# A change to a kernel

A Trainium2 kernel in Tile. Each change is traced through the code before it is run; then its result is given, and at the end why.

## The inputs

From the reference program:

~~~python
D_MODEL = 1024
BATCH = 1
SEQ = 1024
DEPTH = 1
GRID_W = 64
CTX_LEN = 256
MLSTM_HEADS = 4
MLSTM_DH = 128
MLSTM_W = MLSTM_HEADS * MLSTM_DH
MLSTM_CHUNK = 64
QK_CONV = 3
N_GATES = 4 * MLSTM_HEADS
ATTN_HEADS = 8
KV_HEADS = 2
ATTN_DH = 64
ATTN_W = ATTN_HEADS * ATTN_DH
KV_W = KV_HEADS * ATTN_DH
GQA_GROUP = ATTN_HEADS // KV_HEADS
WINDOW = 128
ATTN_BLOCK = 128
ROPE_BASE = 10000.0
ROPE_AXIS_PAIRS = ATTN_DH // 4
MIX_W = MLSTM_W + ATTN_W
IN_SPLITS = (2 * MLSTM_W, 3 * MLSTM_W, 4 * MLSTM_W, 4 * MLSTM_W + N_GATES,
             4 * MLSTM_W + N_GATES + ATTN_W, 4 * MLSTM_W + N_GATES + ATTN_W + KV_W)
IN_COLS = 4 * MLSTM_W + N_GATES + ATTN_W + 2 * KV_W
D_FF = 2816
FFN_CONV = 3
EPS = 1e-6
POOL_WINDOWS = (2, 4, 8, 16)
POOL_GROUP = D_MODEL // 8
POOL_WIDTH = len(POOL_WINDOWS) * POOL_GROUP
DIL_PAIRS = ((128, 1), (512, 4), (2048, 16))
DIL_HEADS_PER_GROUP = 4
DIL_HEADS = len(DIL_PAIRS) * DIL_HEADS_PER_GROUP
DIL_HEAD_DIM = 64
REL_BUCKETS = 32
def setup_inputs(seed=0):
    out = dict(first_inputs(seed))
    for name, value in second_inputs(seed + 1).items():
        if name != "x":
            out[name + "_2"] = value
    return out
def setup_inputs(seed=0):
    import zlib
    import numpy as np
    out = dict(_drawn_inputs(seed))
    spreads = {}
    factors = {'ctx': 2.746,
     'norm_mix': 8.0,
     'norm_ffn': 7.132,
     'qk_conv_b': 64.0,
     'mlstm_norm': 8.0,
     'attn_sink': 8.0,
     'ffn_conv_b': 8.0,
     'attn_norm_g_2': 4.157,
     'pool_scale_2': 6.547,
     's5_a_re_2': 64.0,
     's5_a_im_2': 28.352,
     's5_log_dt_2': 30.144,
     's5_b_re_2': 40.448,
     's5_b_im_2': 39.688,
     's5_c_re_2': 40.776,
     's5_c_im_2': 39.776,
     'ffn_norm_g_2': 13.094,
     'final_norm_g_2': 8.019,
     'rel_bias_2': 3.092}
    for name, (base, spread) in spreads.items():
        noise = np.random.default_rng([zlib.crc32(name.encode()), seed]).standard_normal(out[name].shape)
        drawn = base * np.exp(spread * noise) if base else spread * noise
        out[name] = jnp.asarray(drawn.astype(out[name].dtype))
    for name, factor in factors.items():
        out[name] = (out[name] * factor).astype(out[name].dtype)
    return out
~~~

## The kernel

This version passes the check below. Parts that the changes do not touch are left out, as marked.

~~~python
import math
from contextlib import ExitStack
import numpy as np
import concourse.bass as bass
import concourse.tile as tile
from concourse import mybir
F32 = mybir.dt.float32
F32R = mybir.dt.float32r
BF16 = mybir.dt.bfloat16
AF = mybir.ActivationFunctionType
ALU = mybir.AluOpType
AX = mybir.AxisListType
PSUM = bass.MemoryType.PSUM
DRAM = bass.MemoryType.DRAM
P = 128
D = 1024
T = 1024
HT = 512
KC = D // P
SLOT = 8 * 129
NCTX = 256
# ... lines 22 to 25 left out
NF = 22
DOWN = (4, 4, 4, 4, 2, 4)
# ... lines 28 to 86 left out
def dil_tables():
# ... lines 88 to 108 left out
    for p in range(32):
        h, nb = p // 8, p % 8
# ... lines 111 to 113 left out
def layout(i):
    A = {}
# ... lines 116 to 123 left out
    W = 512
# ... lines 125 to 166 left out
    w2 = i["w_in_2"][0]
# ... lines 168 to 193 left out
    row = 0
# ... lines 195 to 221 left out
class Kern:
    def __init__(self, ctx, tc, A, OUT, dbg):
        self.ctx, self.tc, self.nc, self.A, self.OUT, self.dbg = ctx, tc, tc.nc, A, OUT, dbg
# ... lines 225 to 227 left out
        self.wp = pool("wp", 2)
        self.s4 = pool("s4", 31)
# ... lines 230 to 234 left out
    def nm(self, s):
        self.n += 1
        return f"{s}_{self.n}"
    def big(self, name="t", dt=F32):
        return self.slot(name, dt)[:, 0:T]
    def slot(self, name="t", dt=F32):
        return self.s4.tile([P, SLOT], dt, tag="s4", name=self.nm(name))
    def small(self, w, name="c", bufs=None):
        return self.sm.tile([P, w], F32, tag=f"sm{w}", name=self.nm(name), bufs=bufs or 4)
    def pmm(self, turn=None):
        i, self.turn = (self.turn, 1 - self.turn) if turn is None else (turn, self.turn)
        return self.mm.tile([P, T], F32, tag=f"mm{i}", name=self.nm("mm"))
    def pax(self, w=512):
        return self.ax.tile([P, w], F32, tag="ax", name=self.nm("ax"))
# ... lines 249 to 254 left out
    def fill(self, fp, bufs=1, turn=None, raw=False):
        if self.todo:
# ... lines 257 to 261 left out
            self.gd[b, m] = self.spill("gd", g)
    def setup(self):
        self.gd, self.raw, self.todo = {}, set(), [(b, m) for b in range(4) for m in range(KC)]
        nc, cp, A = self.nc, self.cp, self.A
# ... lines 266 to 287 left out
    def split_w(self, w, to=None):
        n = w.shape[-1]
        if to is not None:
# ... lines 291 to 293 left out
        hi = self.wp.tile([P, HT], F32R, tag="wh", name=self.nm("wh"), bufs=4)[:, :n]
        lo = self.wp.tile([P, HT], F32R, tag="wl", name=self.nm("wl"), bufs=4)[:, :n]
        self.split(w, hi, lo)
        return [[t[:, c : c + P] for c in range(0, n, P)] for t in (hi, lo)]
    def gemm(self, hi, lo, targets, first=True, last=True, k0=0, **kw):
        nc = self.nc
        n = len(targets[0][1])
        for k in range(n):
            wh, wl = hi[k0 + k], lo[k0 + k]
            s = first and k == 0
            e = last and k == n - 1
            for ps, xh, xl in targets:
                nc.tensor.matmul(ps, lhsT=wh, rhs=xh[k], start=s, stop=False, **kw)
            for ps, xh, xl in targets:
                nc.tensor.matmul(ps, lhsT=wh, rhs=xl[k], start=False, stop=False, **kw)
            for ps, xh, xl in targets:
                nc.tensor.matmul(ps, lhsT=wl, rhs=xh[k], start=False, stop=e, **kw)
# ... lines 311 to 320 left out
    def split(self, src, hi, lo, scale=None):
        nc = self.nc
        if scale is None:
            first = nc.scalar.activation(hi, src, AF.Copy)
            nc.vector.tensor_tensor(lo, src, hi.bitcast(F32), ALU.subtract)
        else:
            first = nc.scalar.activation(hi, src, AF.Copy, scale=scale)
            nc.vector.scalar_tensor_tensor(lo, src, scale, hi.bitcast(F32), ALU.mult, ALU.subtract)
        return first
    def rsqrt(self, y, v, w):
# ... lines 331 to 338 left out
        for _ in range(3):
            nc.vector.tensor_tensor(t, y, y, ALU.mult)
            nc.vector.tensor_tensor(t, t, hv, ALU.mult)
            last = nc.vector.scalar_tensor_tensor(y, t, 1.5, y, ALU.add, ALU.mult)
        return last
    def sumsq(self, acc, x, first, g=None, eng=None):
        nc = self.nc
        kw = {} if g is None else {"scale": g}
        if first:
            return nc.scalar.activation(acc, x, AF.Square, **kw), None
        sq = self.big("sq")[:, : x.shape[-1]]
        a = nc.scalar.activation(sq, x, AF.Square, **kw)
        return a, (eng or nc.vector).tensor_tensor(acc, acc, sq, ALU.add)
    def colsum(self, acc):
        nc = self.nc
        nb = acc.shape[-1] // P
        ps = self.pax(2 * nb)
        for b in range(nb):
            nc.tensor.matmul(ps[:, 2 * b : 2 * b + 2], lhsT=acc[:, b * P : (b + 1) * P], rhs=self.ones[:, 0:2], start=True, stop=True)
        return ps[:, 0 : 2 * nb : 2]
    def bcast(self, out, y):
        nc = self.nc
        nb = out.shape[-1] // P
        ps = self.pax()
# ... lines 363 to 368 stand in the diff
        self.nc.vector.tensor_scalar(v, self.colsum(acc), 1.0 / D, EPS, ALU.mult, ALU.add)
        self.lastr = self.rsqrt(y, v, nb)
        return y
    def rstd(self, out, acc):
        nb = out.shape[-1] // P
# ... lines 374 to 381 stand in the diff
        v, t, y = self.small(2 * nb, "v"), self.small(nb, "t"), self.small(2 * nb, "y")
        cg = self.colsum(accg)
        nc.vector.tensor_scalar(v[:, :nb], self.colsum(acc), 1.0 / D, EPS, ALU.mult, ALU.add)
        nc.vector.reciprocal(t, v[:, :nb])
        nc.vector.tensor_tensor(t, cg, t, ALU.mult)
        nc.vector.tensor_scalar(v[:, nb:], t, 1.0 / D, EPS, ALU.mult, ALU.add)
        self.rsqrt(y, v, 2 * nb)
        r1, r2 = y[:, :nb], y[:, nb:]
        nc.vector.tensor_tensor(r2, r2, r1, ALU.mult)
        self.bcast(out2, r2)
        self.bcast(out1, r1)
    def norm_split(self, x, r, g, s, hi, lo, eng=None, low=None):
# ... lines 394 to 396 left out
        if s is None:
            nc.vector.scalar_tensor_tensor(t, x, g, r, ALU.mult, ALU.mult)
        else:
            nc.vector.scalar_tensor_tensor(t, x, g, r, ALU.mult, ALU.mult)
            nc.scalar.activation(hi, t, AF.Identity, bias=s)
            nc.vector.scalar_tensor_tensor(lo, t, s, hi.bitcast(F32), ALU.add, ALU.subtract)
            return
        nc.scalar.activation(hi, t, AF.Copy)
        (low or nc.vector).tensor_tensor(lo, t, hi.bitcast(F32), ALU.subtract)
# ... lines 406 to 408 left out
    def ada_setup(self, pp, n):
        nc, A = self.nc, self.A
        t = pp.tile([P, D], F32, name="csil") if n == "c" else pp.tile([P, T], F32, tag="wtl", name=self.nm("csil"), bufs=4)
# ... lines 412 to 414 left out
    def ada_cols(self, mt, c, out, w, pool=False, load=True):
# ... lines 416 to 424 left out
        else:
            junk = self.sm.tile([P, D], BF16, tag="junk", name=self.nm("junk"), bufs=1)
            nc.vector.tensor_tensor_reduce(junk, w, c, 1.0, b, ALU.mult, ALU.add, out[:, mt : mt + 1])
    def block1_mix(self):
        nc, tc, A = self.nc, self.tc, self.A
# ... lines 430 to 438 left out
        xs = [self.big("x") for _ in range(KC)]
        acc, rx = self.big("acc"), self.big("rx")
# ... lines 441 to 456 left out
        def low(k, h):
            nc.vector.scalar_tensor_tensor(hl2[h][k], ts[k, h], self.adaT[:, k : k + 1], hh2[h][k].bitcast(F32), ALU.add, ALU.subtract)
        wa = []
        def fetch(n):
            for k in range(len(wa), min(n, KC)):
                wa.append([self.big("wa"), self.big("wa")])
                for i in range(2):
                    self.last = nc.sync.dma_start(wa[k][i], A["w_ada"][8 * i + k])
        def columns(k):
            if k < KC:
                self.ada_cols(k, csil, self.adaT, wa[k][0], True, False)
                self.ada_cols(8 + k, csil, self.adaT, wa[k][1], False, False)
                gmix(self.adaT, k)
        raw = []
        def weights(i):
            to = [pp.tile([P, T], F32R, tag="wtl", name=self.nm("we"), bufs=4) for _ in range(2)] if i == 2 else [None] * 2
# ... lines 473 to 476 left out
        def products(i, k):
            hi, lo = early[i]
            self.gemm(hi, lo, [(pe[i][h], hh2[h][k : k + 1], hl2[h][k : k + 1]) for h in range(2)], first=k == 0, last=k == KC - 1, k0=k)
        with tc.manual_schedule():
# ... lines 481 to 489 left out
            for h in range(2):
                for k in range(KC):
                    self.sumsq(acc[:, halves[h]], xs[k][:, halves[h]], k == 0)
# ... lines 493 to 532 left out
        after = ExitStack()
# ... lines 534 to 536 left out
        spill = {}
        cos, sin = self.big("cos"), self.big("sin")
        def project(m, ch=None, cl=None):
# ... lines 540 to 542 left out
            pc = None
            if ch:
                pc = self.pax()[:, :NCTX]
# ... lines 546 to 581 left out
        for m in (12, 13, 14, 15):
            ps, _ = project(m)
# ... lines 584 to 589 left out
        cht = [self.big("ch", F32R) for _ in range(2)]
        clt = [self.big("cl", F32R) for _ in range(2)]
# ... lines 592 to 610 left out
        ps, pc = project(16, ch, cl)
        t = self.big("kcs")[:, :NCTX]
        nc.scalar.activation(t, pc, AF.Copy)
# ... lines 614 to 616 left out
        spill[16] = self.spill("ka", rope(ps))
# ... lines 618 to 626 left out
        for g, (c0, cw, per) in enumerate(groups):
            wth, wtl = token_weights(c0, cw, per) if g else tw
            for b in range(10):
                ps = self.pax()
                pa = ps[:, :cw]
                for k in range(KC):
# ... lines 633 to 636 left out
                    nc.tensor.matmul(pa, lhsT=a[0], rhs=wth[k], start=k == 0, stop=False)
                    nc.tensor.matmul(pa, lhsT=a[0], rhs=wtl[k], start=False, stop=False)
                    nc.tensor.matmul(pa, lhsT=a[1], rhs=wth[k], start=False, stop=k == KC - 1)
                if c0 == 0:
                    nc.scalar.activation(vx[b][:, 0:3, 0:128], pa.rearrange("p (h e) -> p h e", h=3), AF.Copy)
# ... lines 642 to 656 left out
        lstm = self.mlstm(ep, km, kc, qm, vx, [spill[m] for m in range(8, 12)], G)
        win = self.window(ep, qad, spill[16], kcd, va)
        for m in range(8):
            if m == 6:
                next(lstm)
            if m == 5:
                next(win)
            ps, pc = project(m, *((ch, cl) if m < 4 else ()))
# ... lines 665 to 667 left out
            (km if m < 4 else qm).append(self.spill("qk", y))
            if m < 4:
                y = ep.tile([P, NCTX], F32, tag="kc", name=self.nm("kc"), bufs=4)
                silu_conv(y, pc, NCTX, j)
                kc.append(y)
            for _ in range(4):
                c = later.pop(0)
                self.ada_cols(c, csil, self.adaT, self.wp.tile([P, D], F32, tag="w", name=self.nm("wa"), bufs=3))
# ... lines 676 to 682 left out
        ys, first = {}, self.load_w(A["w_out"][0], D)
# ... lines 684 to 691 left out
        xs = [self.big("x") for _ in range(KC)]
        def out(m, h):
            x = xs[m][:, h * HT : (h + 1) * HT]
            nc.sync.dma_start(x, A["xT"][m * P : (m + 1) * P, h * HT : (h + 1) * HT])
            hi, lo = self.load_w(A["w_out"][m], D) if m or h else first
            ps = self.pmm()[:, 0:HT]
            self.gemm([hi[k] for k in order], [lo[k] for k in order], [(ps, yh[h], yl[h])])
            nc.vector.scalar_tensor_tensor(x, ps, self.adaT[:, 16 + m : 17 + m], x, ALU.mult, ALU.add)
        return self.finish(xs, out, lambda k: (self.adaT[:, 32 + k : 33 + k], self.adaT[:, 24 + k : 25 + k]))
    def finish(self, xs, out, gain):
        nc = self.nc
# ... lines 703 to 715 stand in the diff
            for m in range(KC):
                out(m, 0 if sl is L else 1)
                self.sumsq(acc[:, sl], xs[m][:, sl], m == 0)
                self.dump(f"xf{m}", xs[m])
                nc.sync.dma_start(xd[m][:, sl], xs[m][:, sl])
                if sl is R:
                    norm(m, L, nc.vector)
# ... lines 723 to 731 stand in the diff
        pairs = list(zip(xs[:4], xs[4:]))
        def split(name, k, t):
            if k % 2 == 0:
                pair = [self.half_tiles(2, n) for n in ("bh", "bl")]
                for i in range(2):
                    B.setdefault(name, ([], []))[i].extend(pair[i])
# ... lines 738 to 744 stand in the diff
        yield
        for k, (x, y) in enumerate(pairs):
            norm(k + 4, R, nc.gpsimd)
            sub(nc.gpsimd, x[:, R], y[:, R], x[:, R])
            split("B22", k, y[:, R])
        yield
        for k, (x, y) in enumerate(pairs):
            nc.vector.tensor_tensor(x[:, L], x[:, R], x[:, L], ALU.add)
            split("T2", k, x[:, L])
        yield
        for k, (x, y) in enumerate(pairs):
            sub(nc.gpsimd, y[:, L], y[:, L], x[:, L])
            split("T3", k, x[:, R])
        yield
# ... lines 759 to 822 stand in the diff
            for _ in range(5):
                next(new)
            cur = new
        next(cur)
        return out
    def down(self, fp, W, xd, yd, add):
        nc = self.nc
        xs = []
        L, R = slice(0, HT), slice(HT, T)
        big = lambda: fp.tile([P, T], F32, tag="g", name=self.nm("g"), bufs=8)
        def build(j0, pn, B):
            n = pn // 2
            new = self.big if j0 <= DOWN[0] else big
            def put(name, k, t):
                if name not in B:
                    if n == 1:
                        u = self.big("bf", F32R)
                        B[name] = [u[:, L]], [u[:, R]]
                    elif n == 2:
                        B[name] = self.half_tiles(n, "bh"), self.half_tiles(n, "bl")
                    else:
                        us = [self.big("bf", F32R) for _ in range(n)]
                        B[name] = [u[:, L] for u in us], [u[:, R] for u in us]
                hi, lo = B[name]
                self.split(t, hi[k], lo[k])
            ts = []
            for k in range(n):
                x, y = new(), new()
                for sl in (L, R):
                    nc.sync.dma_start(x[:, sl], yd[j0 + k][:, sl])
                nc.sync.dma_start(y, yd[j0 + n + k])
                ts.append((x, y))
            sub = lambda o, x, y: nc.gpsimd.tensor_tensor(o, x, y, ALU.subtract)
            each = list(enumerate(ts))
            for k, (x, y) in each:
                put("B11", k, x[:, L])
            yield
            for k, (x, y) in each:
                t = self.sm.tile([P, HT], F32, tag="it", name=self.nm("t1"), bufs=2)
                sub(t, x[:, R], x[:, L])
                put("T1", k, t)
            yield
            for k, (x, y) in each:
                sub(x[:, R], y[:, R], x[:, R])
                nc.gpsimd.tensor_tensor(x[:, L], x[:, R], x[:, L], ALU.add)
                put("T2", k, x[:, L])
            yield
            for k, (x, y) in each:
                put("B21", k, y[:, L])
            yield
            for k, (x, y) in each:
                put("B22", k, y[:, R])
            yield
            for k, (x, y) in each:
                put("T3", k, x[:, R])
            yield
            for k, (x, y) in each:
                sub(y[:, L], y[:, L], x[:, L])
                put("T4", k, y[:, L])
            yield
        def plain(j0, pn, B):
            for j in range(pn):
                hi, lo = (fp.tile([P, T], F32R, tag="g", name=self.nm("g"), bufs=8) if j0 and j < 3 else self.big("g", F32R) for _ in range(2))
                for tag, sl in (("it", L), ("dt", R)):
                    y = self.sm.tile([P, HT], F32, tag=tag, name=self.nm("y"), bufs=2)
                    nc.sync.dma_start(y, yd[j0 + j][:, sl])
                    self.split(y, hi[:, sl], lo[:, sl])
                for a, b in zip(("hi", "lo"), (hi, lo)):
                    B.setdefault(a, []).append(b)
                yield
        def row(m, j0, pn, B):
            hi, lo = self.load_w(W[m, :, j0 * P : (j0 + pn) * P], pn * P)
            ps = self.pmm()
            self.gemm(hi, lo, self.xtargets(ps, self.halves(B["hi"]), self.halves(B["lo"])))
            add(m, xs[m], ps)
        def pair(m, j0, pn, B):
# ... lines 899 to 905 left out
            def fetch():
                w = self.wp.tile([P, D], F32, tag="w", name=self.nm("w"), bufs=3)
                nc.sync.dma_start(w[:, : 4 * c].rearrange("p (a c) -> p a c", a=2), W[m : m + 5 : 4, :, j0 * P : (j0 + pn) * P].rearrange("a p c -> p a c"))
                v["A1"], v["A2"] = ws = w[:, : 2 * c], w[:, 2 * c : 4 * c]
                v["a11"], v["a12"], v["a21"], v["a22"] = (t[:, i * c : (i + 1) * c] for t in ws for i in range(2))
            def sums():
                t = v["t"] = big()
                v["s1"], v["s2"], v["s3"] = t[:, 0:c], t[:, c : 2 * c], v["a11"]
                comb(v["s1"], v["a21"], v["a22"], ALU.add)
                comb(v["s2"], v["s1"], v["a11"], ALU.subtract)
            def sums2():
                comb(v["s3"], v["a11"], v["a21"], ALU.subtract)
                comb(v["a21"], v["a12"], v["s2"], ALU.subtract)
# ... lines 919 to 924 left out
            def cut4():
                (v["S3"],) = cut(v["s3"])
            def prod(bank, a, b, q, **k):
                if bank not in v:
                    if bank == "c":
                        v["c"] = self.pax()
                    else:
                        ps = self.pmm()
                        v["a"], v["b"] = ps[:, L], ps[:, R]
                ps = v[bank]
                self.gemm(*v[a], [(ps,) + tuple(B[b])], skip_group_check=True, **k)
                mo = m + 4 * (q // 2)
                x = xs[mo][:, (L, R)[q % 2]]
                add(mo, x, ps)
# ... lines 939 to 947 left out
        plan, j0, at = [], 0, 0
        B = {}
        make = lambda i: plain if i in PLAIN or i == len(DOWN) - 1 else build
        first = make(0)(0, DOWN[0], B)
        for i, pn in enumerate(DOWN[:-1]):
# ... lines 953 to 960 left out
            j0, B = j0 + pn, {}
# ... lines 962 to 966 left out
        for _ in first:
# ... lines 968 to 971 left out
        for _, f in plan:
# ... lines 973 to 987 left out
    def window(self, ep, qd, kd, kcd, va):
        nc, A = self.nc, self.A
        ID = self.c("ident")
# ... lines 991 to 1018 left out
        def scores(n, v):
            lo_, hi_ = span(n)
            nk = 2 + hi_ - lo_
            W = nk * P
# ... lines 1023 to 1037 left out
                    s = self.mp.tile([P, 640], F32, tag="ws", name=self.nm("ws"), bufs=5)
# ... lines 1039 to 1068 left out
                t = self.wp.tile([P, 512], F32, tag="wh", name=self.nm("pt"), bufs=4)
# ... lines 1070 to 1106 left out
    def mlstm(self, ep, km, kc, qm, vx, so, G):
# ... lines 1108 to 1124 left out
        R = self.pax(256)
# ... lines 1126 to 1176 left out
        for h in range(4):
# ... lines 1178 to 1186 left out
            for g in range(3):
# ... lines 1188 to 1192 left out
                for d in range(2):
                    for n in range(g * 4, g * 4 + nn):
# ... lines 1195 to 1198 left out
                        eng = nc.vector if d == 0 else nc.scalar
# ... lines 1200 to 1204 left out
            yield
# ... lines 1206 to 1226 left out
            yield
# ... lines 1228 to 1231 left out
            for half in range(2):
# ... lines 1233 to 1236 left out
                for d in range(2):
                    pd = self.pax()
                    for j in range(4):
                        c = col(d, blk(d, half * 4 + j + 2), h)
                        nc.tensor.matmul(
# ... lines 1242 to 1246 left out
                            skip_group_check=True,
# ... lines 1248 to 1253 left out
                    nc.tensor.matmul(pd, lhsT=self.identb, rhs=masks[d].unsqueeze(1).to_broadcast([P, 4, P]), start=False, stop=True, skip_group_check=True)
# ... lines 1255 to 1260 left out
            yield
# ... lines 1262 to 1288 left out
            yield
# ... lines 1290 to 1302 left out
                pt = self.pax()
                for j in range(4):
                    n = half * 4 + j
                    nc.tensor.transpose(pt[:, j * P : (j + 1) * P], hid[:, n * P : (n + 1) * P], ID)
                sl = slice(half * 512, half * 512 + 512)
                nc.vector.scalar_tensor_tensor(sg[:, sl], pt, self.smc("mlstm_norm", h), sg[:, sl], ALU.mult, ALU.mult)
            yield sg
    def block1_ffn(self, xd, B, steps):
        nc, tc, A = self.nc, self.tc, self.A
# ... lines 1312 to 1328 stand in the diff
            def out(m, h):
                hi, lo = w(m)
                ps = self.pmm()[:, 0:HT]
                self.gemm(hi, lo, [(ps, gh[h], gl[h])])
                add(m, xs[m][:, h * HT : (h + 1) * HT], ps)
            self.block2_norm(xs, out)
    def block2_norm(self, xs, out):
        nc, A = self.nc, self.A
        gg = self.gg
        self.xh = [self.big("xh", F32R) for _ in range(KC)]
        self.xl = [self.big("xl", F32R) for _ in range(KC)]
        self.xd = [self.dp.tile([P, T], F32, name=self.nm("xd"), tag=f"xd{k}") for k in range(KC)]
        r1, r2 = self.big("r1"), self.big("r2")
        def norm(k, h):
            sl = slice(h * HT, (h + 1) * HT)
            self.norm_split(xs[k][:, sl], r2[:, sl], gg[:, k : k + 1], None, self.xh[k][:, sl], self.xl[k][:, sl], low=nc.gpsimd if h == 0 else nc.vector)
        self.xh2, self.xl2 = self.halves(self.xh), self.halves(self.xl)
        self.first = []
        def early(m):
            hi, lo = self.load_w(A["w_sbqk"][m], D)
            ps = self.pax()
            self.gemm(hi, lo, [(ps, self.xh2[0], self.xl2[0])])
            self.first.append((ps, hi, lo))
        for h in range(2):
            sl = slice(h * HT, (h + 1) * HT)
            acc = self.big("acc")
            for m in range(KC):
                out(m, h)
                self.sumsq(acc[:, 0:HT], xs[m][:, sl], m == 0)
                self.sumsq(acc[:, HT:T], xs[m][:, sl], m == 0, g=self.smc("final_norm", m), eng=nc.gpsimd)
                if h == 1:
                    norm(m, 0)
# ... lines 1361 to 1363 left out
            self.rstd_twice(r1[:, sl], r2[:, sl], acc[:, 0:HT], acc[:, HT:T])
        for k in range(KC):
            norm(k, 1)
        for k in range(KC):
            self.dump(f"x2{k}", xs[k])
            nc.vector.scalar_tensor_tensor(xs[k], xs[k], self.smc("final_norm", k), r1, ALU.mult, ALU.mult)
            nc.sync.dma_start(self.xd[k], xs[k])
# ... lines 1371 to 1373 left out
    def tm_weights(self, src, cw, pool=None):
        nc = self.nc
        wh, wl = [], []
        per = T // cw
        for k0 in range(0, KC, per):
            w = self.wp.tile([P, T], F32, tag="w", name=self.nm("wt"), bufs=3)
            nc.sync.dma_start(w.rearrange("p (k c) -> p k c", k=per), src[k0 : k0 + per].rearrange("k p c -> p k c"))
            hi, lo = ((pool or self.s4).tile([P, T] if pool else [P, SLOT], F32R, tag=f"{n}{k0}" if pool else "s4", name=self.nm(n))[:, 0:T] for n in ("wth", "wtl"))
# ... lines 1382 to 1392 left out
    def spill(self, name, t):
        d = self.dp.tile([P, T], F32, name=self.nm(name), tag=self.nm(name))
        self.nc.sync.dma_start(d, t)
        return d
    def stick(self):
        nc, tc, A = self.nc, self.tc, self.A
        out = []
        vs = []
        def heads(h):
            r = []
            for m in (h, 4 + h):
                hi, lo = self.big("sqh", F32R), self.big("sql", F32R)
                scale = 128 ** -0.5 if m < 4 else None
                if h:
                    wh, wl = self.load_w(A["w_sbqk"][m], D)
                    ps = self.pmm(1)
                    self.gemm(wh, wl, self.xtargets(ps, self.xh2, self.xl2))
                    last = self.split(ps, hi, lo, scale=scale)
                else:
                    ps, wh, wl = self.first.pop(0)
                    self.split(ps, hi[:, 0:HT], lo[:, 0:HT], scale=scale)
                    ps = self.pmm(m // 4)[:, 0:HT]
                    self.gemm(wh, wl, [(ps, self.xh2[1], self.xl2[1])])
                    last = self.split(ps, hi[:, HT:T], lo[:, HT:T], scale=scale)
                r += [hi, lo]
            return r, last
        with tc.tile_pool(name="sbv", bufs=1) as vp:
            wh, wl = self.tm_weights(A["w_sbv"], 512, vp)
            qk, last = heads(0)
            with tc.issue_after(last.ins):
# ... lines 1423 to 1431 left out
        with tc.tile_pool(name="sb", bufs=1) as fp:
# ... lines 1433 to 1437 left out
            nc.vector.tensor_tensor(m01, self.ones, self.c("tril"), ALU.subtract)
# ... lines 1439 to 1485 left out
            for h in range(4):
                o = self.big("osb")
                pc = self.pmm(0)
                run = [chain(h, Q, *qk, pc[:, Q * HT : (Q + 1) * HT], o) for Q in range(2)]
                for _ in run[0]:
                    pass
                if h < 3:
                    qk, _ = heads(h + 1)
# ... lines 1494 to 1500 left out
    def dilated(self):
        nc, tc, A = self.nc, self.tc, self.A
        ID = self.c("ident")
        out = []
        with tc.tile_pool(name="dl", bufs=1) as fp:
# ... lines 1506 to 1515 left out
            for g, dil in enumerate((1, 4, 8)):
# ... lines 1517 to 1525 left out
                for h in range(4):
# ... lines 1527 to 1529 left out
                    pb = self.pax(256)
# ... lines 1531 to 1575 left out
                for n in range(8):
                    prev = n > 0 if g == 0 else (n % 2 == 1 if g == 1 else False)
                    k0, c0 = ((n - 1) * P, 0) if prev else (n * P, P)
                    W = 256 - c0
                    sl = slice(n * P, (n + 1) * P)
                    s4 = fp.tile([P, 4, 256], F32, tag="ds", name=self.nm("ds"), bufs=2)
# ... lines 1582 to 1622 left out
                for i in range(2):
                    last = nc.tensor.transpose(pt[0:32, i * P : (i + 1) * P], mst[:, g, i].rearrange("p h n -> p (h n)"), ID)
# ... lines 1625 to 1685 left out
    def s5(self):
        nc, tc, A = self.nc, self.tc, self.A
        ID = self.c("ident")
        V, G = nc.vector, nc.gpsimd
        out, out2 = [], []
        with tc.tile_pool(name="s5", bufs=1) as fp:
# ... lines 1692 to 1700 left out
            pa = fp.tile([P, 65], F32, name="pa")
# ... lines 1702 to 1803 left out
            B = self.slot("B")[:, 0:1024].rearrange("p (v g c) -> p v g c", v=2, g=32)
# ... lines 1805 to 1826 left out
            for q in range(4):
# ... lines 1828 to 1857 left out
                RT = v8(self.big("RT"))
# ... lines 1859 to 1867 left out
                pc, pss, t8 = (fp.tile([P, 8, 1], F32, tag="ph" + n, name=self.nm("ph")) for n in "cst")
# ... lines 1869 to 1893 left out
                for j in range(2):
                    j4 = slice(4 * j, 4 * j + 4)
                    p1, p2 = self.pax(), self.pax()
                    for g in range(4):
                        o = slice(g * P, (g + 1) * P)
                        R = RT[:, 4 * j + g, :]
# ... lines 1900 to 1951 left out
            for m in range(4):
# ... lines 1953 to 1955 left out
                for j in (4 + m, m):
                    hi, lo = self.load_w(A["w_glu"][j], 512)
                    p = self.pmm()
                    self.gemm(hi, lo, self.xtargets(p, yh, yl))
# ... lines 1960 to 1964 left out
                out.append(self.spill("ys5", g))
                self.fill(fp, 2)
        return out, out2
    def pool(self, fp, out):
        nc, A = self.nc, self.A
        rec = fp.tile([P, 16], F32, name="rec")
        nc.sync.dma_start(rec, A["pool_rec"])
        wp = fp.tile([P, 4, P], F32, name="pw")
        nc.sync.dma_start(wp, A["pool_w"].rearrange("g c d -> c g d"))
        for g in range(4):
            hi, lo = self.load_w(A["w_pool"][g], D)
            ps = self.pmm()
            self.gemm(hi, lo, self.xtargets(ps, self.xh2, self.xl2))
# ... lines 1978 to 1980 left out
            for e in range(g + 1):
                k = 1 << e
                n = self.big("ws")
# ... lines 1984 to 1988 left out
            nc.vector.tensor_tensor(s[:, 0:w], s[:, 0:w], u[:, 0:w], ALU.subtract)
            nc.vector.scalar_tensor_tensor(s[:, w:T], s[:, w:T], 1.0 / w, u[:, w:T], ALU.mult, ALU.subtract)
            yield
# ... lines 1992 to 1996 left out
            out.append(self.spill("yp", s))
            yield
    def gate(self, g, b, m, turn=None, raw=False):
        hi, lo = self.load_w(self.A["w_gate"][b, m], D)
        pg = self.pmm(turn)
        self.gemm(hi, lo, self.xtargets(pg, self.xh2, self.xl2))
# ... lines 2003 to 2013 left out
    def merge(self, gd):
        nc, tc, A, ys = self.nc, self.tc, self.A, self.ys
        ex = ExitStack()
        fp = ex.enter_context(tc.tile_pool(name="mg", bufs=8))
        mg, ws = [], []
        for n, b in enumerate(ORDER):
            yh, yl = self.branch(b) if n else self.yb
            for m in range(KC):
# ... lines 2022 to 2028 left out
                while len(ws) < min(4 * KC, n * KC + m + (2 if (b, m) in gd else 1)):
                    i, j = divmod(len(ws), KC)
                    i = ORDER[i]
                    ws.append(self.load_w(A[f"w_br{i}"][j], len(ys[i]) * P))
                hi, lo = ws[n * KC + m]
                pb = self.pmm()
                self.gemm(hi, lo, self.xtargets(pb, yh, yl))
                if n == 0:
                    t = fp.tile([P, T], F32, tag="mg", name=self.nm("mg"))
                    nc.vector.scalar_tensor_tensor(t, g, 1.0, pb, ALU.add, ALU.mult)
                    mg.append(t)
                else:
                    nc.vector.scalar_tensor_tensor(g, g, 1.0, pb, ALU.add, ALU.mult)
                    (nc.vector if n == 3 and m > 3 else nc.gpsimd).tensor_tensor(mg[m], mg[m], g, ALU.add)
        mh = [self.half_tiles(KC, "mh") for _ in range(2)]
        ml = [self.half_tiles(KC, "ml") for _ in range(2)]
# ... lines 2045 to 2048 left out
        ex.close()
        xs = [self.big("x") for _ in range(KC)]
        def proj(m, h):
            x = xs[m][:, h * HT : (h + 1) * HT]
            nc.sync.dma_start(x, self.xd[m][:, h * HT : (h + 1) * HT])
            hi, lo = self.load_w(A["w_out2"][m], D)
            ps = self.pmm()[:, 0:HT]
            self.gemm(hi, lo, [(ps, mh[h], ml[h])])
            nc.vector.tensor_tensor(x, ps, x, ALU.add)
        return self.finish(xs, proj, lambda k: (self.smc("ffn_norm", k), None))
# ... lines 2059 to 2070 stand in the diff
            def norm(k, sl):
                x = xs[k][:, sl]
                nc.vector.scalar_tensor_tensor(x, x, self.smc("final_norm_2", k), r[:, sl], ALU.mult, ALU.mult)
                nc.sync.dma_start(self.OUT["outT"][k * P : (k + 1) * P, sl], x)
            prev, ws, wk = None, [], [self.big("wk", F32R) for _ in range(KC)]
            for h, c0, cw in ((0, 0, 512), (1, 0, 256), (1, 256, 256)):
                sl = slice(h * HT + c0, h * HT + c0 + cw)
                for m in range(KC):
                    if h == 0:
                        while len(ws) < min(KC, m + 3):
                            ws.append(w(len(ws), wk[len(ws)]))
                    hi, lo = ws[m]
                    ps = self.pmm()[:, 0:cw]
                    self.gemm(hi, lo, [(ps, [g[:, c0 : c0 + cw] for g in gh[h]], [g[:, c0 : c0 + cw] for g in gl[h]])])
                    nc.vector.tensor_tensor(xs[m][:, sl], ps, xs[m][:, sl], ALU.add)
                    self.sumsq(acc[:, sl], xs[m][:, sl], m == 0)
                    if prev:
                        while len(todo) > (KC - 1 - m) * KC // (KC - 3):
                            norm(todo.pop(0), prev)
                self.rstd(r[:, sl], acc[:, sl])
# ... lines 2091 to 2096 left out
def build(nc, tc, A, OUT, dbg=None):
    with ExitStack() as ctx:
        K = Kern(ctx, tc, A, OUT, dbg)
        K.block1_ffn(*K.block1_mix())
        ys = K.ys = {}
        ys[2] = K.stick()
        ys[1] = K.dilated()
        ys[3], ys[0] = K.s5()
        K.block2_ffn(*K.merge(K.gd))
def kernel(**inputs):
# ... lines 2107 to 2113 stand in the diff
        A[n] = nc.dram_tensor(f"in_{n}_dram", a.shape, mybir.dt.from_np(a.dtype), kind="ExternalInput").ap()
    out = nc.dram_tensor("out_0_dram", (D, T), F32, kind="ExternalOutput").ap()
    with tile.TileContext(nc) as tc:
        build(nc, tc, A, {"outT": out})
    r = run_bass_kernel_spmd(nc, [maps], core_ids=[0])
    return np.ascontiguousarray(np.asarray(r.results[0]["out_0_dram"]).T)[None]
~~~

## The check

Each version is built for the chip and then run in the instruction-level simulator with its race detector on. The run must end, and the outputs must be finite and agree with the reference within bounds. A version can fail by a data race, a semaphore race, a deadlock, NaN or inf, wrong values, a read of memory that it has not written, or a refusal by the build. The simulator fills memory that was never written with NaN and refuses most reads of bytes that still belong to an earlier tile. Tile gives a tile its slot at its first write; tiles of one tag take their slots in the order in which the code first writes them, while other ready work may be reordered; a deadlock over slots is found when the kernel is built.

## Change 1, to the kernel above

~~~diff
--- before.py
+++ after.py
@@ -363,6 +363,7 @@
         for b in range(nb):
             nc.tensor.matmul(ps[:, b * P : (b + 1) * P], lhsT=y[:, b : b + 1].to_broadcast([P, P]), rhs=self.c("ident"), start=True, stop=True)
         nc.scalar.activation(out, ps[:, : nb * P], AF.Copy)
+        return ps[:, : nb * P]
     def rstd_tokens(self, acc):
         nb = acc.shape[-1] // P
         v, y = self.small(nb, "v"), self.small(nb, "y")
@@ -374,8 +375,8 @@
         y = self.rstd_tokens(acc)
         for b in range(0, nb, 4):
             n = min(4, nb - b)
-            self.bcast(out[:, b * P : (b + n) * P], y[:, b : b + n])
-        return self.lastr
+            row = self.bcast(out[:, b * P : (b + n) * P], y[:, b : b + n])
+        return row
     def rstd_twice(self, out1, out2, acc, accg):
         nc = self.nc
         nb = acc.shape[-1] // P
@@ -703,13 +704,14 @@
         acc, r = self.big("acc"), self.big("r")
         L, R = slice(0, HT), slice(HT, T)
         xd = [self.dp.tile([P, T], F32, name=self.nm("xf"), tag=self.nm("xf")) for _ in range(KC)]
-        def norm(k, sl, eng):
+        def norm(k, sl, eng, row=None):
             x = xs[k][:, sl]
             g, s = gain(k)
+            row = r[:, sl] if row is None else row
             if s is None:
-                nc.vector.scalar_tensor_tensor(x, x, g, r[:, sl], ALU.mult, ALU.mult)
+                nc.vector.scalar_tensor_tensor(x, x, g, row, ALU.mult, ALU.mult)
             else:
-                eng.tensor_tensor(x, x, r[:, sl], ALU.mult)
+                eng.tensor_tensor(x, x, row, ALU.mult)
                 nc.scalar.activation(x, x, AF.Identity, scale=g, bias=s)
         B = {}
         for sl in (L, R):
@@ -723,9 +725,9 @@
                     if m % 4 == 0:
                         B[("B11", "B21")[m // 4]] = hi, lo = self.half_tiles(4, "bh"), self.half_tiles(4, "bl")
                     self.split(xs[m][:, L], hi[m % 4], lo[m % 4])
-            self.rstd(r[:, sl], acc[:, sl])
-        return xd, B, self.factors(xs, B, norm)
-    def factors(self, xs, B, norm):
+            row = self.rstd(r[:, sl], acc[:, sl])
+        return xd, B, self.factors(xs, B, norm, row)
+    def factors(self, xs, B, norm, row):
         nc = self.nc
         L, R = slice(0, HT), slice(HT, T)
         sub = lambda eng, o, x, y: eng.tensor_tensor(o, x, y, ALU.subtract)
@@ -738,7 +740,7 @@
             hi, lo = B[name]
             self.split(t, hi[k], lo[k])
         for k, (x, y) in enumerate(pairs):
-            norm(k, R, nc.vector)
+            norm(k, R, nc.vector, row)
             t = self.big("t1")[:, L]
             sub(nc.vector, t, x[:, R], x[:, L])
             split("T1", k, t)
@@ -759,64 +761,91 @@
         for k, (x, y) in enumerate(pairs):
             split("T4", k, y[:, L])
         yield
-    def pair(self, fp, wa, wv, B, act):
+    def pair(self, fp, wa, wv, B, hidden, out, first=None):
         nc = self.nc
         w = self.wp.tile([P, D], F32, tag="w", name=self.nm("w"), bufs=3)
         nc.sync.dma_start(w, wa)
-        w2 = fp.tile([P, D], F32, tag="w2", name=self.nm("w2"), bufs=2)
+        w2 = fp.tile([P, D], F32, tag="w2", name=self.nm("w2"), bufs=3)
         nc.sync.dma_start(w2, wv)
         a11, a12, a21, a22 = w[:, 0:HT], w[:, HT:D], w2[:, 0:HT], w2[:, HT:D]
         def combine(x, y, op):
-            t = fp.tile([P, HT], F32, tag="ws", name=self.nm("ws"), bufs=4)
+            t = fp.tile([P, HT], F32, tag="ws", name=self.nm("ws"), bufs=8)
             nc.gpsimd.tensor_tensor(t, x, y, op)
             return t
-        def prod(ps, w, b):
+        def prod(ps, w, b, first=True, last=True):
             hi, lo = self.split_w(w)
-            self.gemm(hi, lo, [(ps,) + B[b]])
-            return ps
-        add = lambda out, x, y, eng=nc.vector: eng.tensor_tensor(out, x, y, ALU.add)
+            self.gemm(hi, lo, [(ps,) + B[b]], first=first, last=last, skip_group_check=True)
+        add = lambda out, x, y: nc.vector.tensor_tensor(out, x, y, ALU.add)
         copy = lambda x, ps: nc.scalar.activation(x, ps, AF.Copy)
-        ps = self.pmm()
-        a = fp.tile([P, T], F32, tag="a", name=self.nm("a"), bufs=2)
-        v = fp.tile([P, T], F32, tag="v", name=self.nm("v"), bufs=2)
-        a0, a1, v0, v1 = a[:, 0:HT], a[:, HT:T], v[:, 0:HT], v[:, HT:T]
+        if first is None:
+            ps = self.pmm()
+            pa, pc = ps[:, 0:HT], ps[:, HT:T]
+        else:
+            pa, pc = first
+        a = fp.tile([P, T], F32, tag="a", name=self.nm("a"), bufs=3)
+        v1 = fp.tile([P, HT], F32, tag="v", name=self.nm("v"), bufs=3)
+        a0, a1 = a[:, 0:HT], a[:, HT:T]
         s1 = combine(a21, a22, ALU.add)
         s2 = combine(s1, a11, ALU.subtract)
-        copy(a0, prod(ps[:, 0:HT], a11, "B11"))
+        prod(pa, a11, "B11", last=False)
+        copy(a0, pa)
         yield
-        p2 = prod(ps[:, HT:T], a12, "B21")
+        if pc is None:
+            pc = self.pax()
+        prod(pc, a12, "B21")
+        add(a0, pc, a0)
         yield
-        copy(v1, prod(self.pax(), s1, "T1"))
+        pb = self.pax()
+        prod(pb, s1, "T1", last=False)
+        copy(v1, pb)
+        s4 = combine(a12, s2, ALU.subtract)
         yield
-        s4 = combine(a12, s2, ALU.subtract)
-        add(a1, prod(self.pax(), s4, "B22"), v1)
+        def p3():
+            prod(pb, s4, "B22", first=False)
+        def p6():
+            prod(pa, s2, "T2", first=False, last=False)
+            copy(a1, pa)
+        if first is None:
+            p6()
+            s3 = combine(a11, a21, ALU.subtract)
+            yield
+            p3()
+        else:
+            p3()
+            s3 = combine(a11, a21, ALU.subtract)
+            yield
+            p6()
+        add(a1, pb, a1)
+        y = hidden(a)
         yield
-        add(v0, prod(self.pax(), s2, "T2"), a0)
-        add(a0, p2, a0)
-        add(v1, v1, v0, nc.gpsimd)
-        add(a1, a1, v0, nc.gpsimd)
+        prod(pa, s3, "T3", first=False, last=False)
+        add(v1, pa, v1)
         yield
-        s3 = combine(a11, a21, ALU.subtract)
-        p7 = prod(self.pax(), s3, "T3")
-        add(v1, p7, v1)
-        add(v0, p7, v0)
+        prod(pa, a22, "T4", first=False)
+        out(y, pa, v1)
         yield
-        add(v0, prod(self.pax(), a22, "T4"), v0)
-        act(a, v)
-        yield
-    def up(self, fp, W, B, steps, act):
+    def up(self, fp, W, B, steps, hidden):
+        nc = self.nc
         out = []
-        run = lambda j: self.pair(fp, W[j], W[NF + j], B, lambda a, v: out.append(self.spill("y", act(j, a, v))))
-        g = [run(0), run(1)]
+        def gated(y, v0, v1):
+            nc.vector.tensor_tensor(y[:, 0:HT], y[:, 0:HT], v0, ALU.mult)
+            nc.vector.tensor_tensor(y[:, HT:T], y[:, HT:T], v1, ALU.mult)
+            out.append(self.spill("y", y))
+        run = lambda j, *first: self.pair(fp, W[j], W[NF + j], B, lambda a: hidden(j, a), gated, *first)
+        p, q = self.pmm(), self.pmm()
+        g = [run(0, (p[:, 0:HT], q[:, HT:T])), run(1, (p[:, HT:T], None)), run(2, (q[:, 0:HT], None))]
         for n in range(6):
             if n > 1:
                 next(steps)
             for i in g:
                 next(i)
         next(steps)
-        next(g[0])
-        cur = g[1]
-        for j in range(2, NF):
+        for i in g:
+            next(i)
+        cur = run(3)
+        for _ in range(6):
+            next(cur)
+        for j in range(4, NF):
             new = run(j)
             next(new)
             next(cur)
@@ -1312,17 +1341,15 @@
         with tc.tile_pool(name="f1", bufs=1) as fp:
             cw = fp.tile([P, 4 * NF], F32, name="fcw")
             nc.sync.dma_start(cw, A["ffn_conv"])
-            def act(j, a, v):
+            def hidden(j, a):
                 c = lambda i: cw[:, i * NF + j : i * NF + j + 1]
                 y = self.big("y")
                 nc.scalar.activation(y, a, AF.Identity, scale=c(1), bias=c(3))
                 nc.vector.scalar_tensor_tensor(y[:, 1:T], a[:, 0 : T - 1], c(0), y[:, 1:T], ALU.mult, ALU.add)
                 nc.vector.scalar_tensor_tensor(y[:, 0 : T - 1], a[:, 1:T], c(2), y[:, 0 : T - 1], ALU.mult, ALU.add)
                 nc.scalar.activation(y, y, AF.Gelu_apprx_tanh)
-                nc.vector.tensor_tensor(y[:, 0:HT], y[:, 0:HT], v[:, 0:HT], ALU.mult)
-                nc.gpsimd.tensor_tensor(y[:, HT:T], y[:, HT:T], v[:, HT:T], ALU.mult)
                 return y
-            yd = self.up(fp, A["w_up"], B, steps, act)
+            yd = self.up(fp, A["w_up"], B, steps, hidden)
         with tc.tile_pool(name="f1d", bufs=1) as fp:
             add = lambda m, x, ps: nc.vector.scalar_tensor_tensor(x, ps, self.adaT[:, 40 + m : 41 + m], x, ALU.mult, ALU.add)
             xs, gh, gl, w = self.down(fp, A["w_down"], xd, yd, add)
@@ -2059,12 +2086,10 @@
     def block2_ffn(self, xd, B, steps):
         nc, tc, A = self.nc, self.tc, self.A
         with tc.tile_pool(name="f2", bufs=1) as fp:
-            def act(j, a, v):
+            def hidden(j, a):
                 nc.scalar.activation(a, a, AF.Silu)
-                nc.vector.tensor_tensor(a[:, 0:HT], a[:, 0:HT], v[:, 0:HT], ALU.mult)
-                nc.gpsimd.tensor_tensor(a[:, HT:T], a[:, HT:T], v[:, HT:T], ALU.mult)
                 return a
-            yd = self.up(fp, A["w_up2"], B, steps, act)
+            yd = self.up(fp, A["w_up2"], B, steps, hidden)
         with tc.tile_pool(name="f2d", bufs=1) as fp:
             xs, gh, gl, w = self.down(fp, A["w_down2"], xd, yd, lambda m, x, ps: nc.vector.tensor_tensor(x, ps, x, ALU.add))
             acc, r = self.big("acc"), self.big("r")
@@ -2107,7 +2132,7 @@
     import concourse.bacc as bacc
     from concourse.bass_utils import run_bass_kernel_spmd
     arrays = layout({n: np.asarray(v) for n, v in inputs.items()})
-    nc = bacc.Bacc("TRN2", target_bir_lowering=False, num_devices=1)
+    nc = bacc.Bacc("TRN2", target_bir_lowering=False, num_devices=1, dynamic_dma_scratch_size=2048)
     A, maps = {}, {}
     for n, a in arrays.items():
         maps[f"in_{n}_dram"] = a
~~~

### Trace

1. The hunks, in order.
- `bcast` and `rstd` return the PSUM row, a `pax` tile.
- `finish.norm` takes an optional `row`; `factors` hands the R-half row to `norm(k, R, nc.vector, row)`.
- `pair`: `w2` bufs 2→3, `ws` 4→8, `a` 2→3, `v` becomes [P, HT] with bufs 3; accumulation groups stay open in `pa` and `pb` across yields.
- `up`: `p, q = self.pmm(), self.pmm()`, three pairs start together; `gated` reads PSUM.
- `act` becomes `hidden` in both blocks.
- `dynamic_dma_scratch_size=2048`.

2. Arithmetic of `pair`. With P1=a11·B11, P2=a12·B21, P5=s1·T1, P3=s4·B22, P6=s2·T2, P7=s3·T3, P4=a22·T4, the old code formed a0=P1+P2, a1=P5+P3+P1+P6, v1=P5+P1+P6+P7, v0=P1+P6+P7+P4.
New: `copy(a0, pa)` takes P1, `add(a0, pc, a0)` adds P2. `copy(v1, pb)` takes P5; `p3` leaves pb=P5+P3. `p6` leaves pa=P1+P6, copied to a1, then `add(a1, pb, a1)`. T3 makes pa=P1+P6+P7 and `add(v1, pa, v1)` adds P5. T4 completes v0 in pa. All four sums match.
Each copy is traced before the next accumulation into its bank, so Tile orders them. The Trainium skill, "PSUM — Partial Sum Buffer", allows a synchronised read of a partial sum mid-group.

3. Written-bits. A [128, 1024] fp32 `pmm` tile is 4 KiB per partition, two banks; each half and each `pax(512)` tile is one bank. Initial phase: run0 has pa=p L, pc=q R; run1 has pa=p R; run2 has pa=q L. Does a `start=True` land in an open group's bank? The same page says a first matmul clears only the bank holding its output. q R carries only run0's closed P2. Each `pb` is a live tile of its own. In steady state pc is the other bank of `ps`. No group loses its bits.

4. Operands. Each of these VectorE ops has one PSUM tensor input: `add(a0, pc, a0)`, `add(a1, pb, a1)`, `add(v1, pa, v1)`, `tensor_tensor(y, y, v0)`. `row` reaches only the `nc.vector` call of `norm`; the GpSimd call `norm(k + 4, R, nc.gpsimd)` falls back to `r[:, sl]`, which `bcast` still writes. With nb=4 `rstd` loops once, so `row` covers all 512 R columns. ScalarE and VectorE reading that bank are serialised by Tile's same-bank tracking. The `rstd` return value changed; the printed callers other than `finish` ignore it, and any others are left out.

5. The `ax` tag. The pool's bufs line is left out. mm0 and mm1 take four of eight banks, which caps `ax` at four; `p1, p2 = self.pax(), self.pax()` needs two. First writes in order: `row`; n=1: pc1, pc2; n=2: pb0, pb1, pb2; after the phase, pb3.
`row` is last read in factors stage 1, traced at n=2 before pb0. pc1 and pc2 are freed by their `add(a0, pc, a0)` at once. At n=1 the live count is row plus one or two.
At n=2: pb0, pb1, pb2 all stay open until `add(a1, pb, a1)` at n=4. That needs three slots. With fewer, pb2's write would wait on pb0's `add`, which needs `p3` and `p6` of run0; whether that cycles depends on the weight tags of step 6. In `block2_norm` the passing code keeps two `self.first` tiles alive (`heads(0)` pops for m in (0, 4)) while `rstd_twice` takes more `pax` tiles for h=1, with `cg` still unread when `self.colsum(acc)` is written. If `early` runs at lines 1361 to 1363, that is four live. Those lines are not printed, so four is indicated, and three fits inside it.

6. `wh`/`wl`, bufs 4. Each `split_w` is consumed by the gemm traced straight after it. That gemm depends on B tiles from steps traced earlier: B11, B21 from `finish`; T1 before n=2; B22 before n=3 (`p3` first); T2 before n=4 (`p6`); T3 before n=5; T4 after the loop. `next(steps)` runs 4+1=5 times, and `factors` has five yields. The dictionary keys exist at each use. Weights preloaded by code left out cannot be counted here.

7. `ws`, bufs 8. Allocation order in the initial phase: s1,s2 ×3 (6 live). At n=2, per run s1 is consumed by `prod(pb, s1, ...)` before s4 is made: live peaks at 6. At n=3, s4 is consumed and s3 made. Even with rotation, allocations 9 (s4 of run2) and 10 to 12 (s3) reuse slots of s1_0, s2_0, s1_1, s2_1. Is s2_0, last read at n=4, a blocker for s3_0 at n=3? Tile allocates from a free pool, where s1 slots are already released; s3_0 is only read at n=5, and `p6` of run0 does not depend on it. No cycle forms.

8. `w` (bufs 3), `w2`, `a`, `v`. Three runs hold three of each. `w` is last read by `combine(a11, a21)` at n=3, `w2` by T4's split. run(3)'s `w2` waits for run0's T4 split, traced earlier. In block 2 `hidden` returns `a`, which lives until the spill; three slots serve three runs. `B21` uses a12 and does not overwrite it.

9. `pmm` turns. p=mm(i), q=mm(1-i). run(3) takes mm(i), free once run0 and run1 finish `gated`, all traced before it. For j=4: `next(new)` writes mm(1-i), free after run2. Then `next(cur)` ends run3, and five more segments bring run4 to six of seven yields. Run5 takes mm(i) after run3 is done. The last j=21 ends with `next(cur)`. `out` is appended in order 0,1,2,3,…,21. Each generator is advanced exactly seven times, with seven yields on both branches.

10. `s4` tag, 31 slots. At the start of `up`: 8 xs, `r`, B11 and B21 tiles, later T1, B22, T2, T3. `half_tiles` is left out; at two halves per slot each name costs 4 slots. The new order frees B11, B21 after n=1, as before. In block 1, `y` now lives from n=4 to the end, three at once, beside xs (8), T2/T3/T4 (12) and released B tiles: about 23 to 27, but B tiles serve all 22 pairs. Corrected count: seven names ×4 = 28 persist. The xs are freed by stage: x tiles after T3 (n=5 step), y tiles during T4. At n=4: 5 names=20, xs 8, y0..2 3 gives 31; `r` was last read in stage 2, `acc` and `t1` earlier. T3 at n=5 needs 4 more: `split("T3", k)` allocates 2 slots at k=0, and x tiles free only after those splits. That is 33 if y holds slots first. Does y0's first write precede T3's? Same tag, code order: y0..2 at n=4, then T3. y frees only after T4's product.

11. Testing step 10. Names before T3: B11, B21, T1, B22, T2 = 20 slots; xs 8; y 3; total 31. x_k is still read by `sub(y L, y L, x L)` and `split("T3", k, x[:, R])`, so it frees only after T3's tiles are written; y_k xs need T4. The three `y` need T3 and T4. No slot frees. The old code peaked at 28+2, then 28 with y xs 4 +24+2=30, which fits 31 and supports four slots per name. If each half took a whole slot, 56 would exceed 31; a slot of `SLOT = 8 * 129` columns holds at most two halves of `HT = 512`, so four per name is the minimum. The cycle holds.

12. Space: the pool grows by about 4+8+4−2=14 KiB against 14 KiB of scratch freed; no total can be formed.

13. Forecast. The `s4` exhaustion at T3 in `block1_ffn` is certain on every schedule, given write order within the tag, and should be found at build as a slot deadlock. A space refusal is possible but unshown.

Verdict before the run: it deadlocks (chance of passing: 30 in 100).

### Result

The version deadlocked.

~~~text
DeadlockException: Deadlock detected!
Tile w_1488_7175 (needed by I-7176, InstDMACopy from kernel.py::767) is waiting for a slot of tag 'w' of pool 'wp' (bufs=3); all of that tag's slots are held by w_1411_6766, w_1434_6889, w_1461_7032.
Tile w2_1435_6891 (needed by I-6892, InstDMACopy from kernel.py::769) is waiting for a slot of tag 'w2' of pool 'f1' (bufs=3); all of that tag's slots are held by w2_1316_6271, w2_1324_6298, w2_1412_6768.
Tile bh_1385_6628 (needed by I-6630, InstActivation from kernel.py::324) is waiting for a slot of tag 's4' of pool 's4' (bufs=31); all of that tag's slots are held by bh_1241_5881, bh_1242_5882, bh_1273_6065, bh_1274_6066, bh_1340_6380, bh_1344_6394, bh_1359_6467, bh_1361_6479, bh_1372_6543, bh_1374_6551, bl_1243_5883, bl_1244_5884, bl_1275_6067, bl_1276_6068, bl_1341_6381, bl_1345_6395, bl_1360_6468, bl_1362_6480, bl_1373_6544, bl_1375_6552, x_1152_5477, x_1153_5478, x_1154_5479, x_1155_5480, x_1156_5481, x_1157_5482, x_1158_5483, x_1159_5484, y_1378_6576, y_1381_6599, y_1384_6622.
Tile wh_1403_6726 (needed by I-6728, InstActivation from kernel.py::324) is waiting for a slot of tag 'wh' of pool 'wp' (bufs=4); all of that tag's slots are held by wh_1389_6643, wh_1391_6660, wh_1393_6677, wh_1399_6706.
If the tiles on a line above must be live at the same time, raise bufs= for their tag or give some of them another tag.
  line 2141, in kernel: with tile.TileContext(nc) as tc:
~~~

## Trying a fix

Steps 10 and 11 found it: `bh_1385` is T3's first tile, and the 31 `s4` slots hold ten bh, ten bl, eight x and three y. The `w`, `w2` and `wh` lines follow from it. The first three pairs must call `hidden` after T4's tiles are written.

~~~diff
--- before.py
+++ after.py
@@ -817,9 +817,11 @@
             p6()
         add(a1, pb, a1)
-        y = hidden(a)
+        y = hidden(a) if first is None else None
         yield
         prod(pa, s3, "T3", first=False, last=False)
         add(v1, pa, v1)
         yield
+        if y is None:
+            y = hidden(a)
         prod(pa, a22, "T4", first=False)
         out(y, pa, v1)
~~~

T3 now starts at 28 slots and T4 at 24 plus four, each peaking at 30 as x and y tiles free. Afterwards 28 factor tiles and three y fill exactly 31. Each `a` lives one segment longer, still before `run(3)` takes its slot. Later pairs keep the early `hidden`, with at most one unspilled y traced at a time. SBUF space and the `ax` count stay unproved, because their pool lines are left out. Chance of passing: 80 in 100.

The patched version passed the check.

The run confirms that the slot deadlock is gone; the patched version was not run on a chip. The patch cures the fault. It gives up the early `hidden` of the opening three pairs, in block 2 too, where `hidden` takes no `s4` tile. "must call `hidden` after T4's tiles" is too strong: a `y` outside `s4` needs no delay. "Each `a` lives one segment longer" is false: block 1's opening three live two longer, and block 2's live no longer than before, because there `a` is held until its spill either way.

## Why change 1 failed

By the check's stated rule, tiles of one tag are first written in code order, so a tile that asks for a slot waits behind those written before it. Here no holder could release: the B tiles serve all 22 pairs, the `x` tiles are still read by the T3 and T4 splits, and each `y` is last read in `gated`, after the T3 and T4 products. The passing kernel was protected because it first wrote `y` inside `act`, after T4's product.

On a chip. The build stops while the instructions are being ordered, so no program exists and nothing reaches a chip.

The trace in hindsight. The forecast was right, and steps 10 and 11 decided it. Four slots per name rested on the left-out `half_tiles`; the message confirms it.

Step 10's "The new order frees B11, B21 after n=1, as before" is false: both serve all 22 pairs, as the same step then says. Its "about 23 to 27" was corrected there to 31.

Step 5 guessed four `ax` slots from unprinted lines. The patched version opens the same three `pb` tiles and passes, so the `ax` slots suffice. It also has the same pools, which settles step 12's space doubt.

To carry over. When a change moves a tile's first write earlier in a shared tag with fixed `bufs`, or starts more pipelines at once, count the live tiles at each first write in code order. Then, where the slots are all held, check whether any holder can release without the tile that waits or one first written after it.
